# A change to a kernel

A Trainium2 kernel in raw Bass. Each change is traced through the code before it is run; then its result is given, and at the end why.

## The inputs

From the reference program:

~~~python
D_MODEL = 1024
BATCH = 1
SEQ = 256
DEPTH = 2
HEAD_DIM = 64
GROUP_W = D_MODEL // 4
MIX_W = 4 * GROUP_W
DIFF_HEADS = GROUP_W // HEAD_DIM
DIFF_QK_DIM = HEAD_DIM // 2
CONV_W = GROUP_W
CONV_KERNEL = 31
GMLP_HEADS = GROUP_W // HEAD_DIM
GMLP_W = GROUP_W
CHUNK = 128
FOX_HEADS = GROUP_W // HEAD_DIM
FOX_W = GROUP_W
D_FF = ((8 * D_MODEL // 3 + 127) // 128) * 128
Q_BLOCK = 128
N_MOD = 9
EPS = 1e-6
NEG_INF = -1e30
DIFF_Q0 = 0
DIFF_K0 = DIFF_Q0 + DIFF_HEADS * 2 * DIFF_QK_DIM
DIFF_V0 = DIFF_K0 + DIFF_HEADS * 2 * DIFF_QK_DIM
CONV0 = DIFF_V0 + DIFF_HEADS * HEAD_DIM
GMLP0 = CONV0 + 2 * CONV_W
FOX_Q0 = GMLP0 + 2 * GMLP_W
FOX_K0 = FOX_Q0 + FOX_W
FOX_V0 = FOX_K0 + FOX_W
FOX_F0 = FOX_V0 + FOX_W
IN_COLS = FOX_F0 + FOX_HEADS
HG_HEADS = 4
HG_DK = 128
HG_DV = 128
HG_WIDTH = HG_HEADS * HG_DK
HG_CHUNK = 64
AT_HEADS = 8
AT_KV_HEADS = 2
AT_HEAD_DIM = 64
AT_WIDTH = AT_HEADS * AT_HEAD_DIM
AT_KV_WIDTH = AT_KV_HEADS * AT_HEAD_DIM
WINDOW = 128
ATT_BLOCK = 128
def setup_inputs(seed=0):
    out = dict(first_inputs(seed))
    for name, value in second_inputs(seed + 1).items():
        if name != "x":
            out[name + "_2"] = value
    return out
def setup_inputs(seed=0):
    import zlib
    import numpy as np
    out = dict(_drawn_inputs(seed))
    spreads = {}
    factors = {'diff_qk_g': 5.321,
     'diff_out_g': 3.071,
     'conv_b': 4.621,
     'conv_norm_g': 3.65,
     'conv_norm_b': 8.0,
     'gmlp_norm_g': 7.01,
     'gmlp_norm_b': 8.0,
     'fox_qk_g': 8.0}
    for name, (base, spread) in spreads.items():
        noise = np.random.default_rng([zlib.crc32(name.encode()), seed]).standard_normal(out[name].shape)
        drawn = base * np.exp(spread * noise) if base else spread * noise
        out[name] = __import__('jax').numpy.asarray(drawn.astype(out[name].dtype))
    for name, factor in factors.items():
        out[name] = (out[name] * factor).astype(out[name].dtype)
    return out
~~~

## The kernel

This version passes the check below. Parts that the changes do not touch are left out, as marked.

~~~python
from contextlib import ExitStack
import concourse.bass as bass
from concourse import mybir
ALU = mybir.AluOpType
ACT = mybir.ActivationFunctionType
AX = mybir.AxisListType
F32 = mybir.dt.float32
F32R = mybir.dt.float32r
BF16 = mybir.dt.bfloat16
I32 = mybir.dt.int32
U8 = mybir.dt.uint8
P = 128
EPS = 1e-6
NEG = -1e30
GELU_A = 0.044715
GELU_B = -2.0 * 0.7978845608028654
LAM_INIT = (0.8 - 0.6, 0.8 - 0.6 * 0.7408182206817179)
MAGIC = 1597463007.0
# ... lines 19 to 24 stand in the diff
    def __call__(self, ins):
        ins.then_inc(self.sem, 1)
        self.k += 1
        self.eng.wait_ge(self.sem, self.k)
def program(nc, x, c, ada_w, ada_b, norm_g, ffn1_w_in, ffn1_w_out, ffn2_w_in, ffn2_w_out, w_in, w_out,
            diff_qk_g, diff_lambda, diff_out_g, conv_w, conv_b, conv_norm_g, conv_norm_b, gmlp_norm_g,
            gmlp_norm_b, gmlp_ws, gmlp_bs, fox_qk_g, fox_fb, norm_gains_2, w_ffn1_gate_2, w_ffn1_up_2,
            w_ffn1_down_2, w_in_2, hgrn_lower_bounds_2, hgrn_head_gain_2, attn_sinks_2, w_branch_hgrn_2,
            w_branch_attn_2, w_out_2, w_ffn2_gate_2, w_ffn2_up_2, w_ffn2_down_2, out):
    LAYERS, D, NADA = ada_w.shape
    S = x.shape[1]
    KC = D // P
    DFF = ffn1_w_out.shape[1]
    GROUPS = DFF // 256
    UNIT = 2048
    LOADED = 64
    CONVK = conv_w.shape[1]
# ... lines 42 to 45 left out
    with ExitStack() as ctx:
# ... lines 47 to 58 left out
        gain = sb("gain", [P, D])
# ... lines 60 to 63 left out
        rstat = sb("rstat", [P, 2, 4])
# ... lines 65 to 103 left out
        xs = u8[:, :].rearrange("p (a d) -> p a d", a=2)
        hid32 = u8[:, 0:512].rearrange("p (a f) -> p a f", a=2)
        prod = sq8[:, 0:512].rearrange("p (a f) -> p a f", a=2)
        rtmp = sq8[:, 0:1024].rearrange("p (f d) -> p f d", f=2)
        junk = sq8[:, 1024:2048].rearrange("p (f d) -> p f d", f=2)
        sig = sq8[:, 1536:2048].rearrange("p (a f) -> p a f", a=2)
# ... lines 110 to 164 left out
        ps = ctx.enter_context(nc.psum_tensor("ps", [P, 8, 512], F32))
        ACC, PVB, XT, HT, MB = 2, 5, 6, 6, 7
        def sem(name):
            return ctx.enter_context(nc.semaphore(name))
        raw_loaded = [sem(f"raw_loaded{i}") for i in range(3)]
        hi_done, lo_done, unit_used = sem("hi_done"), sem("lo_done"), sem("unit_used")
        x_loaded, c_loaded, out_stored = sem("x_loaded"), sem("c_loaded"), sem("out_stored")
        stage_loaded, smalls_loaded = sem("stage_loaded"), sem("smalls_loaded")
        ada0_loaded = [sem(f"ada0_loaded{i}") for i in range(6)]
        ada0_used = sem("ada0_used")
        adag_loaded, adag_used = sem("adag_loaded"), sem("adag_used")
        adam_loaded = [sem(f"adam_loaded{i}") for i in range(2)]
        adam_used = sem("adam_used")
        acc_zeroed, acc_init, accg_init = sem("acc_zeroed"), sem("acc_init"), sem("accg_init")
        mod_summed, mod_read = sem("mod_summed"), sem("mod_read")
        gate0_summed, gate0_read = sem("gate0_summed"), sem("gate0_read")
        gain_loaded, gate_loaded = sem("gain_loaded"), sem("gate_loaded")
        consts_ready, consts2_ready, dconsts_ready = sem("consts_ready"), sem("consts2_ready"), sem("dconsts_ready")
        ones_ready, bias_loaded = sem("ones_ready"), sem("bias_loaded")
        setup_turned, setup_kept = sem("setup_turned"), sem("setup_kept")
        cond_made, cond_turned, root0_made = sem("cond_made"), sem("cond_turned"), sem("root0_made")
        x0_made = [sem("x0_made0"), sem("x0_made1")]
        dve_step, pe_step, act_step, pool_step = sem("dve_step"), sem("pe_step"), sem("act_step"), sem("pool_step")
        sp_waited, pool_waited, dve_waited = sem("sp_waited"), sem("pool_waited"), sem("dve_waited")
# ... lines 189 to 195 stand in the diff
        tail_turned, tail_hidh, tail_hid = sem("tail_turned"), sem("tail_hidh"), sem("tail_hid")
        diag_ready, diag_used = sem("diag_ready"), sem("diag_used")
        ms_ready, y_ready = sem("ms_ready"), sem("y_ready")
        z_copied = [sem("z_copied0"), sem("z_copied1")]
        mix_names = ("convsig", "conv_in", "conv_done", "foxqk_sq", "foxqk_r", "foxqk", "diffqk_sq", "diffqk",
                     "fx", "fl", "foxcum", "scores", "scores_read", "nmax", "probs", "pnorm", "pturned", "pt",
                     "pv", "outh", "o", "gu_sq", "gu_t", "gu_e", "gu", "lnv", "lny", "gv", "gmix", "dout_sq",
                     "gmixed", "cmean", "cvar_sq", "cexp", "cy", "dout", "craw",
                     "sq", "lam", "sigm", "silu", "hz", "hz1", "hz2", "hz3", "hz4", "ld", "le", "lx", "lmm", "sunk", "esink",
                     "hpv", "hsq", "gates", "branch", "mixed", "mixh", "hcum", "taken", "hgs", "hfin", "att_read")
        s = {n: sem(n) for n in mix_names}
        def cols8(w, l, at, n=256):
            return w.rearrange("l (c p) n -> l p c n", p=P)[l, :, :, at:at + n]
        def half4(w, l, half, at):
            v = w.rearrange("l (h c p) n -> (l h) p c n", c=4, p=P)
            return v[2 * l + half:2 * l + half + 1, :, :, bass.ds(at, 256)].rearrange("l p c n -> p (l c) n")
# ... lines 212 to 295 left out
        def _(sp):
# ... lines 297 to 299 left out
            def load(L, k, pieces, i=0):
                sp.wait_ge(lo_done, L.unit(k, i) + 1)
                sp.sem_inc(sp_waited, 1)
# ... lines 303 to 329 left out
            for L in layers():
                for kind, j, k0 in parts(L.b):
                    n, l = L.sub(j), L.l
                    m = n + 1 if n < 5 else 0
                    if kind == "ffn":
# ... lines 335 to 345 left out
                        def tile_of(two, odd, t):
                            q = 3 * odd + t
                            sp.wait_ge(adam_used, 24 * (m - 1) + 6 * two + (q + 1))
                            sp.sem_inc(sp_waited, 1)
# ... lines 350 to 353 left out
                        def group(i, two=None, odd=0):
                            tiles = m and two is not None
# ... lines 356 to 362 left out
                            if n == 0 and two is None and i == 0:
# ... lines 364 to 366 left out
                            if n == 0 and two is not None:
                                sp.wait_ge(adag_used, 2 * two + (odd + 1))
                                sp.sem_inc(sp_waited, 1)
# ... lines 370 to 385 left out
                    def tiles(i):
                        for q in (2 * i - 6, 2 * i - 5):
                            if 0 <= q < 24:
                                sp.wait_ge(adam_used, 24 * (m - 1) + q + 1)
                                sp.sem_inc(sp_waited, 1)
# ... lines 391 to 422 left out
            for a in range(2):
                sp.wait_ge(h_ready, 4 * (SUBS - 1) + 2 * a + 2)
# ... lines 425 to 460 left out
        def _(pe):
# ... lines 462 to 486 left out
            for a in range(2):
                pe.wait_ge(xs_ready, 2 * a + 2)
                for kc in range(KC):
                    ins = pe.transpose(turned0(kc)[:, a * P:a * P + P], xs[:, a, kc * P:kc * P + P], ident[:, :])
# ... lines 491 to 497 left out
            def first_turn(L):
                pe.wait_ge(minus_ready, 1)
                for f in range(2):
# ... lines 501 to 503 left out
                    for hh in range(2):
                        pe.wait_ge(xh_ready, 2 * f + hh + 1)
                        for a in range(2):
                            for q in (2 * hh, 2 * hh + 1):
                                kc, tok = 4 * f + q, slice(a * P, a * P + P)
# ... lines 509 to 511 left out
                    for a in range(2):
                        for q in range(4):
                            kc, tok = 4 * f + q, slice(a * P, a * P + P)
# ... lines 515 to 543 left out
            def turn_x(n, a, f):
                pe.wait_ge(xs_ready, 4 * n + 2 * a + f + 1)
                if a:
                    pe.wait_ge(x_ready, 4 * n + f + 1)
                for q in range(4):
                    ins = pe.matmul(ps[:, XT + f, q * P:q * P + P],
                                    xs[:, a, 512 * f + q * P:512 * f + q * P + P], ident[:, :], is_transpose=True,
                                    start=(q == 0), stop=True, skip_group_check=True)
                ins.then_inc(xt_done, 1)
            def rest_x(n, a, f):
                pe.wait_ge(xh_ready, 4 * n + 2 * a + f + 1)
                pe.matmul(ps[:, XT + f, :], minus[:, :], xh[:, 4 * f:4 * f + 4, a * P:a * P + P], start=False, stop=True,
                          skip_group_check=True).then_inc(rest_done, 1)
            def ffn(L, n, j, k0):
                g0, h0, m = L.ffn(j) * GROUPS, L.ffn(j) * (GROUPS - 1), (n + 1 if n < 5 else 0)
                def gate_up(k, a, half):
                    wh, wl = as4(whi, k % 3), as4(wlo, k % 3)
                    t = slice(a * P, a * P + P)
# ... lines 562 to 566 left out
                def gate_up_first(k, a, half, part):
                    wh, wl = as4(whi, k % 3), as4(wlo, k % 3)
                    t = slice(a * P, a * P + P)
# ... lines 570 to 580 left out
                def turn_last(a):
                    pe.wait_ge(h32_ready, 2 * (g0 + GROUPS - 1) + a + 1)
                    for f in range(2):
                        ins = pe.transpose(ps[:, HT + a, f * P:f * P + P],
                                           hid32[:, a, f * P:f * P + P], ident[:, :])
                    ins.then_inc(tail_turned, 1)
                def turn_hid(g):
                    pe.wait_ge(h32_ready, 2 * (g0 + g) + 2)
                    for f in range(2):
                        for a in range(2):
                            ins = pe.transpose(ps[:, HT, f * S + a * P:f * S + a * P + P],
                                               hid32[:, a, f * P:f * P + P], ident[:, :])
                    ins.then_inc(ht_done, 1)
                def down(k, a, fs=(0, 1), last=False):
                    wh, wl = as2(whi, k % 3), as2(wlo, k % 3)
                    t = slice(a * P, a * P + P)
# ... lines 597 to 599 left out
                            ah, al = lasth[:, 2 * a + f, :], lastl[:, 2 * a + f, :]
                        for b in range(2):
                            ins = tok3(ps[:, ACC + 2 * a + b, :], ah, al,
                                       wh[:, f, 512 * b:512 * b + 512], wl[:, f, 512 * b:512 * b + 512],
                                       skip_group_check=True)
                    return ins
                def zero_sums():
                    for b in range(4):
                        pe.matmul(ps[:, ACC + b, :], zerow[:, :], zerow[:, 0:1].to_broadcast([P, 512]), start=True,
                                  stop=True, skip_group_check=True)
                if n:
                    turn_x(n, 0, 0)
                    split_ready(L, k0)
                    gate_up_first(k0, 0, 0, 0)
                    turn_x(n, 0, 1)
                    gate_up_first(k0, 0, 0, 1)
                    split_ready(L, k0 + 1)
# ... lines 617 to 625 stand in the diff
                else:
                    first_turn(L)
                    zero_sums()
                def group(i, k, g, sums=None, last=False):
                    if not isinstance(i, int):
                        k, g = k0, i
                    ki = 0 if isinstance(i, int) else i
                    between = sums or (lambda q: None)
                    split_ready(L, k + 2, ki)
                    pe.wait_ge(h32_ready, 2 * (g0 + g) + 1)
                    gate_up(k + 2, 0, 0)
                    between(0)
                    pe.wait_ge(h32_ready, 2 * (g0 + g) + 2)
                    gate_up(k + 2, 1, 0).then_inc(unit_used, 1)
                    between(1)
                    turn_hid(g)
                    split_ready(L, k + 3, ki)
# ... lines 643 to 692 left out
            def scores(L, st, q, k, base, width, gates=False):
# ... lines 694 to 700 left out
                for r0 in sorted({base(h)[0] for h in range(4)}):
                    if last is not None:
# ... lines 703 to 784 left out
            def mix1(L, n, j, k0):
# ... lines 786 to 825 left out
                def branch(q, order):
                    wh, wl = as4(whi, (at + q) % 3), as4(wlo, (at + q) % 3)
                    split_ready(L, at + q)
                    for r, kcs in order:
                        for kc in kcs:
                            if q >= 2:
                                ah, al = xh[:, kc, :], xl[:, kc, :]
                            elif kc < 2:
# ... lines 834 to 841 left out
                def project(u, a):
# ... lines 843 to 846 left out
                    t = slice(a * P, a * P + P)
# ... lines 848 to 902 left out
            def mix0(L, n, j, k0):
# ... lines 904 to 928 left out
                def project(e, a):
# ... lines 930 to 932 left out
                    t = slice(a * P, a * P + P)
# ... lines 934 to 1005 left out
        def _(act):
# ... lines 1007 to 1010 left out
            act.activation(csig[0:KC, :], craw[0:KC, :], ACT.Sigmoid).then_inc(act_setup, 1)
# ... lines 1012 to 1019 left out
                ins.then_inc(setup_kept, 1)
            def setup_exps():
                act.wait_ge(s["lam"], 1)
                act.activation(lamb[:, 4:8], lamb[:, 0:4], ACT.Exp)
                act.activation(lbt[:, 2:4, :], lbt[:, 0:2, :], ACT.Exp).then_inc(act_setup, 1)
            def setup_log():
                act.wait_ge(s["lam"], 2)
                act.activation(lbt[:, 5, :], lbt[:, 4, :], ACT.Ln).then_inc(act_setup, 1)
            def hi(L, k, i=0):
                act.wait_ge(raw_loaded[k % 3], LOADED * L.turn(k, i) + LOADED)
                act.wait_ge(unit_used, L.unit(k, i) + 1)
                if L.b == 0 and unit_form(L, k) == "F":
                    act.activation(as8(whi, k % 3)[:, :, 0:4], as8(raw, k % 3)[:, :, 0:4],
                                   ACT.Copy).then_inc(hi_done, 1)
                else:
                    act.activation(whi[:, k % 3, :], raw[:, k % 3, :], ACT.Copy).then_inc(hi_done, 1)
            def used(L, k, i=0):
# ... lines 1037 to 1042 stand in the diff
                if f == 0:
                    acc_ready(act, n, a)
                if a:
                    act.wait_ge(ysq_ready, 4 * (n - 6) + f + 1)
                    if n < SUBS - 1:
                        act.wait_ge(sq_ready, 4 * (n + 1) + f + 1)
                act.activation(junk[:, f, :], ps[:, ACC + 2 * a + f, :], ACT.Square, scale=scale,
                               accum_out=psq[:, 2 * a + f:2 * a + f + 1]).then_inc(ysq_ready, 1)
            def upper_x(n, a, f):
                act.wait_ge(xt_done, 4 * n + 2 * a + f + 1)
                act.activation(xh[:, 4 * f:4 * f + 4, a * P:a * P + P],
                               ps[:, XT + f, :].rearrange("p (c t) -> p c t", c=4), ACT.Copy).then_inc(xh_ready, 1)
            def lower_x(n, a, f):
                act.wait_ge(rest_done, 4 * (n - 1) + 2 * a + f + 1)
                act.activation(xl[:, 4 * f:4 * f + 4, a * P:a * P + P],
                               ps[:, XT + f, :].rearrange("p (c t) -> p c t", c=4), ACT.Copy).then_inc(x_ready, 1)
            def boundary(n, L, k0):
                post = n - 1 if n > 6 else None
                scale = 1.0 / 32 if (n - 1) % 3 == 1 else 1.0 / 16
                if post is not None:
                    post_square(post, 0, 0, scale)
                    post_square(post, 0, 1, scale)
                if n == SUBS:
# ... lines 1066 to 1071 stand in the diff
                    post_square(post, 1, 0, scale)
                    post_square(post, 1, 1, scale)
                hi(L, k0 + 1)
                upper_x(n, 0, 0)
                if PARTS[n % 3] == "mix":
                    upper_x(n, 0, 1)
                    lower_x(n, 0, 0)
# ... lines 1079 to 1096 stand in the diff
                    upper_x(n, 1, 1)
                    lower_x(n, 1, 0)
                else:
                    lower_x(n, 1, 0)
                    upper_x(n, 1, 1)
                lower_x(n, 1, 1)
            def first():
                act.wait_ge(x_loaded, 16)
                for a in range(2):
                    for f in range(2):
                        if a:
                            act.wait_ge(sq_ready, f + 1)
                        act.activation(junk[:, f, :], h[:, a, 512 * f:512 * f + 512], ACT.Square, scale=1.0 / 32,
                                       accum_out=ssq[:, 2 * a + f:2 * a + f + 1]).then_inc(sq_ready, 1)
                L = layers()[0]
                hi(L, 0)
                act.wait_ge(root0_made, 1)
                for a in range(2):
                    act.activation(xs[:, a, :], h[:, a, :], ACT.Copy, scale=rstat[:, a, 1:2]).then_inc(xs_ready, 2)
                def rounded(f):
                    for hh in range(2):
                        act.wait_ge(x0_made[f], hh + 1)
                        c = slice(2 * hh, 2 * hh + 2)
# ... lines 1120 to 1123 left out
                for q in range(4):
                    ins = act.activation(x0[:, q, :], ps[:, 2 + q // 2, (q % 2) * S:(q % 2) * S + S], ACT.Identity,
                                         bias=mod0[:, 0, 0, q:q + 1], scale=mod0[:, 0, 1, q:q + 1])
# ... lines 1127 to 1130 left out
                rounded(1)
            def summed(m, q):
                act.wait_ge(mod_summed, SUMS[m] + q + 1)
                if q < 2:
                    act.activation(shift[:, 512 * q:512 * q + 512], ps[:, sumb(m), :], ACT.Copy).then_inc(mod_read, 1)
                else:
                    act.activation(gate[:, m % 2, 512 * (q - 4):512 * (q - 4) + 512], ps[:, sumb(m), :], ACT.Copy,
                                   scale=1.0 if m % 3 == 1 else 0.5).then_inc(mod_read, 1)
            def gate0(q):
                act.wait_ge(gate0_summed, q + 1)
                act.activation(gate[:, 0, 512 * q:512 * q + 512], ps[:, MB, :], ACT.Copy,
                               scale=0.5).then_inc(gate0_read, 1)
            def ffn(L, n, j, k0):
                g0, h0, m = L.ffn(j) * GROUPS, L.ffn(j) * (GROUPS - 1), (n + 1 if n < 5 else 0)
                def sigmoid(g, a, k=0, i=0):
                    if a:
# ... lines 1147 to 1153 stand in the diff
                                   ACT.Copy).then_inc(hidh_ready, 1)
                def upper_last(a):
                    act.wait_ge(tail_turned, 2 * L.ffn(j) + a + 1)
                    act.activation(lasth[:, 2 * a:2 * a + 2, :],
                                   ps[:, HT + a, 0:S].rearrange("p (c t) -> p c t", c=2),
                                   ACT.Copy).then_inc(tail_hidh, 1)
                if n == 0:
                    hi(L, k0 + 2)
                sigmoid(0, 0)
                sigmoid(0, 1, k0 + 1)
                hi(L, k0 + 3)
                with act.Fori(0, GROUPS - 3) as i:
                    hi(L, k0 + 4, i)
                    upper(i)
                    hi(L, k0 + 5, i)
                    sigmoid(i + 1, 0)
# ... lines 1170 to 1204 left out
                if n < SUBS - 1:
                    hi(L, k + 9)
                upper_last(1)
            def rs(st, e, y, ms):
                act.wait_ge(ms_ready, e + 1)
                st(act.activation(y, ms, ACT.Ln, bias=epsc[:, 0:1]))
                act.activation(y, y, ACT.Exp, scale=-0.5).then_inc(y_ready, 1)
# ... lines 1212 to 1230 left out
            def mix1(L, n, j, k0):
# ... lines 1232 to 1236 left out
                def decay(n):
# ... lines 1238 to 1240 left out
                    act.activation(e[:, :, 0:b], e[:, :, 0:b], ACT.Exp, scale=-1.0)
# ... lines 1242 to 1260 left out
                st(act.activation(u8h[0], u8h[0], ACT.Exp, scale=-1.0))
# ... lines 1262 to 1271 left out
                st(act.activation(sq8h[0], sq8h[0], ACT.Exp, scale=-1.0))
# ... lines 1273 to 1275 left out
                act.activation(sq8h[1], HQ[:, :, :].rearrange("p h t -> p (h t)"), ACT.Sigmoid).then_inc(s["sigm"], 1)
# ... lines 1277 to 1311 left out
                act.activation(u8h[0], HG[:, :, :].rearrange("p h t -> p (h t)"), ACT.Sigmoid).then_inc(s["sigm"], 1)
                copied(L, 14)
                gb = GA[:, 8:16, :].rearrange("p c t -> p (c t)")
                act.activation(gb, gb, ACT.Sigmoid).then_inc(s["gates"], 1)
# ... lines 1316 to 1333 left out
                act.activation(ga, ga, ACT.Sigmoid).then_inc(s["gates"], 1)
# ... lines 1335 to 1344 left out
            def mix0(L, n, j, k0):
# ... lines 1346 to 1358 left out
                act.activation(zt["cg"], zt["cg"], ACT.Sigmoid, scale=-GELU_B).then_inc(s["gu_e"], 1)
# ... lines 1360 to 1364 left out
                st(act.activation(w, w, ACT.Exp, scale=-1.0))
# ... lines 1366 to 1378 left out
                copy(7, ACT.Sigmoid)
# ... lines 1380 to 1397 left out
                act.activation(zt["dq"], zt["dq"], ACT.Sigmoid, scale=-GELU_B).then_inc(s["gu_e"], 1)
# ... lines 1399 to 1414 left out
                act.activation(zt["cg"], zt["ca"], ACT.Square, scale=2.0).then_inc(s["sq"], 1)
# ... lines 1416 to 1422 left out
                act.activation(zt["cg"], zt["ca"], ACT.Sigmoid).then_inc(s["cexp"], 1)
# ... lines 1424 to 1435 left out
            boundary(SUBS, None, 0)
        @block.vector
        def _(dve):
            tt, ts, stt = dve.tensor_tensor, dve.tensor_scalar, dve.scalar_tensor_tensor
# ... lines 1440 to 1456 left out
            def root(w, low, high, eps):
                m, y, t = w[:, 0:1], w[:, 1:2], w[:, 2:3]
                st(stt(m, low, eps, high, ALU.add, ALU.add))
                ts(y.bitcast(I32), m.bitcast(I32), -0.5, MAGIC, ALU.mult, ALU.add)
                st(ts(w[:, 3:4], m, -0.5, None, ALU.mult))
                for _ in range(3):
                    st(stt(t, y, y, w[:, 3:4], ALU.mult, ALU.mult))
                    st(stt(y, t, 1.5, y, ALU.add, ALU.mult))
                return y
            dve.wait_ge(consts_ready, 1)
            ts(minus[:, :], ident[:, :], -1.0, None, ALU.mult).then_inc(minus_ready, 1)
            def ada_first(i):
# ... lines 1469 to 1475 left out
                stt(o, adaf[:, i % 6], condT[:, 0, k:k + 1], o, ALU.mult, ALU.add).then_inc(ada0_used, 1)
            def first_roots():
                dve.wait_ge(sq_ready, 4)
                m, y, u, half = (rstat[:, :, i] for i in range(4))
                two = ssq[:, :].rearrange("p (a f) -> p a f", a=2)
                st(stt(m, two[:, :, 0], EPS, two[:, :, 1], ALU.add, ALU.add))
                ts(y.bitcast(I32), m.bitcast(I32), -0.5, MAGIC, ALU.mult, ALU.add)
                st(ts(half, m, -0.5, None, ALU.mult))
                for _ in range(3):
                    st(tt(u, y, y, ALU.mult))
                    st(tt(u, u, half, ALU.mult))
                    st(stt(y, u, 1.5, y, ALU.add, ALU.mult))
                dve.sem_inc(root0_made, 1)
            def mod_columns(f):
                dve.wait_ge(mod_summed, 2 * f + 2)
                stt(mod0[:, f, 1, :], ps[:, 6 + f, 4:8], 1.0, condT[:, 1, 4 * f:4 * f + 4], ALU.add, ALU.mult)
                dve.tensor_copy(mod0[:, f, 0, :], ps[:, 6 + f, 0:4]).then_inc(mod_read, 2)
            def rest_first(f):
                for hh in range(2):
                    dve.wait_ge(xh_ready, 2 * f + hh + 1)
                    o = slice(4 * f + 2 * hh, 4 * f + 2 * hh + 2)
# ... lines 1497 to 1539 left out
            def level_masks(part):
# ... lines 1541 to 1549 left out
                for n in ((1,), (2, 3, 4), (5, 6, 7))[part]:
                    b = 1 << (n - 1)
                    st(ts(ge, xf, float(b), None, ALU.is_ge))
                    st(stt(hmask[:, n, :], xf, float(2 * b), ge, ALU.is_lt, ALU.mult))
            def lo(L, k, i=0):
                dve.wait_ge(hi_done, L.unit(k, i) + 1)
                if L.b == 0 and unit_form(L, k) == "F":
                    a = [as8(t, k % 3)[:, :, 0:4] for t in (wlo, raw, whi)]
                else:
                    a = [t[:, k % 3, :] for t in (wlo, raw, whi)]
                tt(a[0], a[1], a[2].bitcast(F32), ALU.subtract).then_inc(lo_done, 1)
            def used(L, k, i=0):
                dve.wait_ge(unit_used, L.unit(k, i) + 4)
            def newton(st, e, ms, y, t, r):
                dve.wait_ge(y_ready, e + 1)
                st(tt(t, y, y, ALU.mult))
                st(stt(t, ms, EPS, t, ALU.add, ALU.mult))
                st(ts(t, t, -0.5, 1.5, ALU.mult, ALU.add))
                st(tt(r, y, t, ALU.mult))
            def residual(n, a, f):
                if f == 0:
                    acc_ready(dve, n, a)
                o = ps[:, accb(n, a) + f, :]
                d = h[:, a, 512 * f:512 * f + 512]
                st(tt(rtmp[:, f, :], o, gate[:, n % 2, 512 * f:512 * f + 512], ALU.mult))
                tt(d, d, rtmp[:, f, :], ALU.add).then_inc(h_ready, 1)
            def post_scaled(n, a, f):
                dve.wait_ge(ysq_ready, 4 * (n - 6) + 2 * a + f + 1)
                if a:
                    dve.wait_ge(h_ready, 4 * n + f + 1)
                st(tt(rtmp[:, f, :], ps[:, ACC + 2 * a + f, :], gate[:, n % 2, 512 * f:512 * f + 512], ALU.mult))
            def post_root(n, a):
                return root(pstat[:, a, :], psq[:, 2 * a:2 * a + 1], psq[:, 2 * a + 1:2 * a + 2],
                            EPS if n % 3 == 1 else 4 * EPS)
            def post_residual(n, a, f, y):
                d = h[:, a, 512 * f:512 * f + 512]
                stt(d, rtmp[:, f, :], y, d, ALU.mult, ALU.add).then_inc(h_ready, 1)
            def finish(n, a):
                if n < 6:
                    residual(n, a, 0)
                    residual(n, a, 1)
                else:
                    post_scaled(n, a, 0)
                    post_scaled(n, a, 1)
                    y = post_root(n, a)
                    post_residual(n, a, 0, y)
                    post_residual(n, a, 1, y)
            def norm_root(n, a):
                dve.wait_ge(sq_ready, 4 * n + 2 * a + 2)
                root(rstat[:, a, :], ssq[:, 2 * a:2 * a + 1], ssq[:, 2 * a + 1:2 * a + 2], EPS)
            def gained(n, a, f):
                c = slice(512 * f, 512 * f + 512)
                return tt(xs[:, a, c], h[:, a, c], gain[:, c], ALU.mult)
            def scale_x(n, a, f):
                o = xs[:, a, 512 * f:512 * f + 512]
                c = slice(512 * f, 512 * f + 512)
                r = rstat[:, a, 1:2]
                if n < 6:
                    if f:
                        st(gained(n, a, f))
                    stt(o, o, r, shift[:, c], ALU.mult, ALU.add).then_inc(xs_ready, 1)
# ... lines 1611 to 1617 stand in the diff
                    return
                if n < 6:
                    dve.wait_ge(mod_read, SUMS[n] + 6)
                    gained(n, 0, 0)
                else:
                    dve.wait_ge(gate_loaded, 16 * (n - 5))
                norm_root(n, 0)
                scale_x(n, 0, 0)
                scale_x(n, 0, 1)
                lo(L, k0 + 1)
                finish(n - 1, 1)
                if n < 6:
                    gained(n, 1, 0)
                norm_root(n, 1)
                scale_x(n, 1, 0)
                scale_x(n, 1, 1)
            def summed(m, q):
                dve.wait_ge(mod_summed, SUMS[m] + q + 1)
                if q == 2:
                    dve.wait_ge(gain_loaded, 16 * m)
                c = slice(512 * (q - 2), 512 * (q - 2) + 512)
                stt(gain[:, c], ps[:, sumb(m), :], 1.0, gain[:, c], ALU.add, ALU.mult).then_inc(mod_read, 1)
# ... lines 1640 to 1647 left out
                dve.wait_ge(lo_done, 5)
                rest_first(1)
            def ada(m, q, two=0):
                at, k = q % 2, 2 * two + q // 3
                dve.wait_ge(adam_loaded[at], (16 * (12 * (m - 1) + q // 2 + 1)) + 48 * two)
                if q == 0:
                    dve.wait_ge(acc_init, 16 * m)
                dve.wait_ge(adam_used, 24 * (m - 1) + 6 * two + (q + 2))
                seg = acc[:, 1024 * (q % 3):1024 * (q % 3) + 1024]
                scalar = condT[:, 0, bass.ds(k, 1)]
                stt(seg, adam[:, at, :], scalar, seg, ALU.mult, ALU.add).then_inc(adam_used, 1)
            def ada_gate(k):
                dve.wait_ge(adag_loaded, 16 * k + 16)
                dve.wait_ge(accg_init, 16)
                dve.wait_ge(adag_used, k + 1)
                stt(accg, adag, condT[:, 0, bass.ds(k, 1)], accg, ALU.mult, ALU.add).then_inc(adag_used, 1)
# ... lines 1664 to 1673 stand in the diff
                       hidh[:, :, :].bitcast(F32).rearrange("p f t -> p (f t)"), ALU.subtract).then_inc(hid_ready, 1)
                def lower_last(a):
                    dve.wait_ge(tail_hidh, 2 * L.ffn(j) + a + 1)
                    c = slice(2 * a, 2 * a + 2)
                    tt(lastl[:, c, :], ps[:, HT + a, 0:S].rearrange("p (c t) -> p c t", c=2),
# ... lines 1679 to 1684 stand in the diff
                    tiles = m and two is not None
                    lo(L, k0 + 4, i)
                    if tiles:
                        ada(m, 3 * odd, two)
                    lower(i)
                    lo(L, k0 + 5, i)
                    product(i + 1, 0)
                    if tiles:
                        ada(m, 3 * odd + 1, two)
                    product(i + 1, 1)
                    if tiles:
                        ada(m, 3 * odd + 2, two)
                    lo(L, k0 + 6, i)
                    if n == 0 and two is not None:
                        ada_gate(2 * two + odd)
                if m:
# ... lines 1701 to 1736 left out
                if n < SUBS - 1:
# ... lines 1738 to 1745 left out
            def logits(L, st, a, tile, mask, scale, g=None):
                dve.wait_ge(s["scores"], seq(L, ROUNDS, a + 1))
                stt(tile[:, :, 0:P], sc0, scale, mask[:, 0:P].unsqueeze(1).to_broadcast([P, 4, P]), ALU.mult, ALU.add)
                stt(tile[:, :, P:3 * P], sc1, scale, mask[:, P:3 * P].unsqueeze(1).to_broadcast([P, 4, 2 * P]),
                    ALU.mult, ALU.add).then_inc(s["scores_read"], 1)
                dve.wait_ge(s["scores_read"], seq(L, ROUNDS, a + 1))
                if g is not None:
                    for h in range(4):
                        ins = stt(tile[:, h, :], dist[:, :], -(2.0 ** -(4 * g + h + 1)), tile[:, h, :], ALU.mult, ALU.add)
# ... lines 1755 to 1757 left out
                if g is not None:
# ... lines 1759 to 1763 left out
            def sums_of(L, st, a, g=None):
                dve.wait_ge(s["probs"], seq(L, ROUNDS, a + 1))
                if g is not None:
# ... lines 1767 to 1776 left out
            def take(L, n):
# ... lines 1778 to 1781 left out
                else:
                    dve.sem_inc(dve_waited, 1)
                    dve.copy_predicated(AT[:, 0:8, :], hmask[:, n:n + 1, :].to_broadcast([P, 8, P]),
                                        stat2.rearrange("p (a t) -> p a t", a=8)).then_inc(s["taken"], 1)
            def mix1(L, n, j, k0):
# ... lines 1787 to 1826 left out
                def mixed(half):
                    c = 4 - 4 * half
                    for p in range(2):
                        dve.wait_ge(s["mixh"], 4 * l + 2 * half + p + 1)
                        o = slice(c + 2 * p, c + 2 * p + 2)
# ... lines 1832 to 1841 left out
                st(stt(u8h[1], hf, 0.0, u8h[0], ALU.min, ALU.subtract))
                tt(u8h[0], u8h[1], hf, ALU.subtract).then_inc(s["hz1"], 1)
                dve.wait_ge(s["hz1"], l + 1)
                for h in range(4):
                    seg = slice(h * S, h * S + S)
# ... lines 1847 to 1854 left out
                for b in range(8):
                    seg = slice((b % 2) * P, (b % 2) * P + P)
                    dve.tensor_tensor_scan(HC[:, b // 2, seg], ones_row[:, :], HF[:, b // 2, seg], 0.0, ALU.mult, ALU.add)
                dve.wait_ge(s["hz2"], l + 1)
                dve.sem_inc(dve_waited, 1)
# ... lines 1860 to 1916 left out
                st(stt(hf, hf, prm[:, HGN + l:HGN + l + 1], root_r, ALU.mult, ALU.mult))
# ... lines 1918 to 1933 left out
            def mix0(L, n, j, k0):
# ... lines 1935 to 1943 left out
                def head_norm(e, y, gains, names, done):
                    newton(st, L.event(e), stat2, y, u8h[1], u8h[0])
                    for i, name in enumerate(names):
                        ins = stt(zt[name], zt[name], gains[:, 2 * l + i:2 * l + i + 1], u8[:, 512 * i:512 * i + 512],
# ... lines 1948 to 1962 left out
                dve.sem_inc(dve_waited, 1)
# ... lines 1964 to 1970 left out
                for _ in range(3):
                    st(tt(tmp, y, y, ALU.mult))
                    st(tt(tmp, tmp, half, ALU.mult))
                    st(stt(y, tmp, 1.5, y, ALU.add, ALU.mult))
# ... lines 1975 to 1986 left out
                st(stt(f, f, 0.0, w, ALU.min, ALU.subtract))
# ... lines 1988 to 2039 left out
                stt(s0f[:, 1024:1536], ps[:, 7, :], dog[:, l:l + 1], s0f[:, 512:1024], ALU.mult,
# ... lines 2041 to 2051 left out
                stt(ca2, mean, -4.0, ca2, ALU.mult, ALU.add).then_inc(s["craw"], 1)
# ... lines 2053 to 2073 left out
            boundary(SUBS, None, 0)
        @block.gpsimd
        def _(pool):
            st = Steps(pool, pool_step)
            def until(sem_, value):
                pool.wait_ge(sem_, value)
                pool.sem_inc(pool_waited, 1)
# ... lines 2081 to 2093 left out
            for k in range(2):
                until(lo_done, 3 + k)
                until(hi_done, k + 1)
# ... lines 2097 to 2103 left out
            def next_gain(n):
                until(xs_ready, 4 * n + 4)
# ... lines 2106 to 2108 left out
                pool.dma_start(gain[:, :], src.rearrange("o d -> (o d)").partition_broadcast(P)
                               ).then_inc(gain_loaded, 16)
                if b:
                    pool.dma_start(gate[:, m % 2, :],
                                   norm_gains_2[l, 2 * j + 1:2 * j + 2].rearrange("o d -> (o d)").partition_broadcast(P)
                                   ).then_inc(gate_loaded, 16)
            def diagonals(l):
                for d in range(TAPS):
                    ch, tap = divmod(d, CONVK)
                    if d >= RING:
                        pool.wait_ge(diag_used, TAPS * l + d - (RING - 1))
                    w = prm[:, CW + 62 * l + 2 * tap + ch:CW + 1 + 62 * l + 2 * tap + ch]
                    pool.tensor_scalar(diag[d % RING], ident[:, :], w, 0.0, ALU.mult, ALU.add).then_inc(diag_ready, 1)
            def late_consts():
                st(pool.memset(wmask[:, :], 0.0))
                for at in (0, 2 * P):
                    st(pool.affine_select(out=wmask[:, at:at + P], in_=wmask[:, at:at + P], compare_op=ALU.is_ge,
                                          fill=NEG, base=0, pattern=[[-1, P]], channel_multiplier=1))
                st(pool.affine_select(out=wmask[:, P:2 * P], in_=wmask[:, P:2 * P], compare_op=ALU.is_gt, fill=NEG,
                                      base=0, pattern=[[1, P]], channel_multiplier=-1))
                st(pool.iota(iot2[:, 0:P], pattern=[[-1, P]], base=0, channel_multiplier=1))
                st(pool.iota(iot2[:, P:3 * P], pattern=[[-1, 2 * P]], base=P, channel_multiplier=1))
                st(pool.tensor_copy(dist[:, :], iot2[:, 0:3 * P]))
# ... lines 2132 to 2140 stand in the diff
                if n == 5:
                    late_consts()
_INS = ["x", "c", "ada_w", "ada_b", "norm_g", "ffn1_w_in", "ffn1_w_out", "ffn2_w_in", "ffn2_w_out", "w_in", "w_out",
        "diff_qk_g", "diff_lambda", "diff_out_g", "conv_w", "conv_b", "conv_norm_g", "conv_norm_b", "gmlp_norm_g",
        "gmlp_norm_b", "gmlp_ws", "gmlp_bs", "fox_qk_g", "fox_fb", "norm_gains_2", "w_ffn1_gate_2", "w_ffn1_up_2",
        "w_ffn1_down_2", "w_in_2", "hgrn_lower_bounds_2", "hgrn_head_gain_2", "attn_sinks_2", "w_branch_hgrn_2",
        "w_branch_attn_2", "w_out_2", "w_ffn2_gate_2", "w_ffn2_up_2", "w_ffn2_down_2"]
def kernel(**inputs):
    import numpy as _np
    import concourse.bacc as _bacc
    from concourse import mybir as _mybir
    from concourse.bass_utils import run_bass_kernel_spmd as _run
    nc = _bacc.Bacc("TRN2", target_bir_lowering=False, num_devices=1)
    arrays, args = {}, []
    for name in _INS:
        a = _np.ascontiguousarray(inputs[name])
        arrays[f"in_{name}_dram"] = a
# ... lines 2158 to 2163 left out
~~~

## The check

Each version is built for the chip and then run in the instruction-level simulator with its race detector on. The run must end, and the outputs must be finite and agree with the reference within bounds. A version can fail by a data race, a semaphore race, a deadlock, NaN or inf, wrong values, a read of memory that it has not written, or a refusal by the build. The simulator fills memory that was never written with NaN and refuses most reads of bytes that still belong to an earlier tile.

## Change 1, to the kernel above

~~~diff
--- before.py
+++ after.py
@@ -19,6 +19,7 @@
 PARTS = ("ffn", "mix", "ffn")
 SUBS = 12
 EVENTS = (4, 1)
+LAZY = (6, 8, 9, 11)
 class Steps:
     def __init__(self, eng, sem):
         self.eng, self.sem, self.k = eng, sem, 0
@@ -189,7 +190,7 @@
         act_setup = sem("act_setup")
         acc_done, h_ready, sq_ready, ysq_ready = sem("acc_done"), sem("h_ready"), sem("sq_ready"), sem("ysq_ready")
         xs_ready, xt_done, xh_ready, x_ready = sem("xs_ready"), sem("xt_done"), sem("xh_ready"), sem("x_ready")
-        rest_done, minus_ready = sem("rest_done"), sem("minus_ready")
+        rest_done, minus_ready, r_ready = sem("rest_done"), sem("minus_ready"), sem("r_ready")
         gu_ready, sig_ready = sem("gu_ready"), sem("sig_ready")
         prod_ready, h32_ready = sem("prod_ready"), sem("h32_ready")
         ht_done, hidh_ready, hid_ready = sem("ht_done"), sem("hidh_ready"), sem("hid_ready")
@@ -617,9 +618,12 @@
                     gate_up_first(k0 + 1, 0, 1, 0)
                     gate_up_first(k0 + 1, 0, 1, 1).then_inc(gu_ready, 1)
                     turn_x(n, 1, 0)
-                    zero_sums()
+                    if n != 6:
+                        zero_sums()
                     gate_up_first(k0, 1, 0, 0)
                     turn_x(n, 1, 1)
+                    if n == 6:
+                        zero_sums()
                     gate_up_first(k0, 1, 0, 1).then_inc(unit_used, 1)
                     gate_up_first(k0 + 1, 1, 1, 0)
                     gate_up_first(k0 + 1, 1, 1, 1).then_inc(unit_used, 1)
@@ -1037,6 +1041,8 @@
                 act.wait_ge(unit_used, L.unit(k, i) + 4)
             def square(n, a, f):
                 act.wait_ge(h_ready, 4 * (n - 1) + 2 * a + f + 1)
+                if a and n in LAZY:
+                    act.wait_ge(sq_ready, 4 * n + f + 1)
                 act.activation(junk[:, f, :], h[:, a, 512 * f:512 * f + 512], ACT.Square, scale=1.0 / 32,
                                accum_out=ssq[:, 2 * a + f:2 * a + f + 1]).then_inc(sq_ready, 1)
             def post_square(n, a, f, scale):
@@ -1066,6 +1072,29 @@
                     post_square(post, 1, 0, scale)
                     post_square(post, 1, 1, scale)
                     return
+                if n in LAZY:
+                    if post is None:
+                        square(n, 0, 0)
+                    hi(L, k0 + 1)
+                    if post is not None:
+                        square(n, 0, 0)
+                    upper_x(n, 0, 0)
+                    if post is not None:
+                        post_square(post, 1, 0, scale)
+                    lower_x(n, 0, 0)
+                    square(n, 0, 1)
+                    if post is not None:
+                        post_square(post, 1, 1, scale)
+                    upper_x(n, 0, 1)
+                    lower_x(n, 0, 1)
+                    hi(L, k0 + 2)
+                    upper_x(n, 1, 0)
+                    square(n, 1, 0)
+                    lower_x(n, 1, 0)
+                    square(n, 1, 1)
+                    upper_x(n, 1, 1)
+                    lower_x(n, 1, 1)
+                    return
                 square(n, 0, 0)
                 square(n, 0, 1)
                 if post is not None:
@@ -1079,18 +1108,12 @@
                     lower_x(n, 0, 1)
                     square(n, 1, 0)
                     square(n, 1, 1)
-                elif post is None:
+                else:
                     lower_x(n, 0, 0)
                     square(n, 1, 0)
                     upper_x(n, 0, 1)
                     square(n, 1, 1)
                     lower_x(n, 0, 1)
-                else:
-                    lower_x(n, 0, 0)
-                    upper_x(n, 0, 1)
-                    square(n, 1, 0)
-                    lower_x(n, 0, 1)
-                    square(n, 1, 1)
                 hi(L, k0 + 2)
                 upper_x(n, 1, 0)
                 if PARTS[n % 3] == "mix":
@@ -1147,7 +1170,13 @@
                         act.wait_ge(unit_used, L.unit(k, i) + 4)
                     else:
                         act.wait_ge(gu_ready, g0 + g + 1)
-                    act.activation(sig[:, a, :], ps[:, a, 0:256], ACT.Sigmoid).then_inc(sig_ready, 1)
+                    if n not in LAZY:
+                        act.activation(sig[:, a, :], ps[:, a, 0:256], ACT.Sigmoid).then_inc(sig_ready, 1)
+                        return
+                    if isinstance(g, int) and g == 0:
+                        act.wait_ge(r_ready, 2 * LAZY.index(n) + a + 1)
+                    act.activation(sig[:, a, :], ps[:, a, 0:256], ACT.Sigmoid,
+                                   scale=rstat[:, a, 1:2]).then_inc(sig_ready, 1)
                 def upper(g):
                     act.wait_ge(ht_done, h0 + g + 1)
                     act.activation(hidh[:, :, :].rearrange("p f t -> p (f t)"), ps[:, HT, :],
@@ -1611,7 +1640,32 @@
                 else:
                     dve.wait_ge(gain_loaded, 16 * n)
                     stt(o, h[:, a, c], r, gain[:, c], ALU.mult, ALU.mult).then_inc(xs_ready, 1)
+            def lazy_boundary(n, L, k0):
+                dve.wait_ge(gate_loaded, 16 * (n - 5))
+                dve.wait_ge(gain_loaded, 16 * n)
+                for a in range(2):
+                    if n > 6:
+                        post_scaled(n - 1, a, 0)
+                        post_scaled(n - 1, a, 1)
+                        y = post_root(n - 1, a)
+                    for f in range(2):
+                        if n > 6:
+                            post_residual(n - 1, a, f, y)
+                        else:
+                            residual(n - 1, a, f)
+                        if a == 0:
+                            dve.wait_ge(h_ready, 4 * (n - 1) + f + 1)
+                            gained(n, 0, f).then_inc(xs_ready, 1)
+                    if a == 0:
+                        lo(L, k0 + 1)
+                token_root(n, 0)
+            def token_root(n, a):
+                norm_root(n, a)
+                dve.sem_inc(r_ready, 1)
             def boundary(n, L, k0):
+                if n in LAZY:
+                    lazy_boundary(n, L, k0)
+                    return
                 finish(n - 1, 0)
                 if n == SUBS:
                     finish(n - 1, 1)
@@ -1664,10 +1718,19 @@
             def ffn(L, n, j, k0):
                 g0, h0, m = L.ffn(j) * GROUPS, L.ffn(j) * (GROUPS - 1), (n + 1 if n < 5 else 0)
                 def product(g, a):
+                    r = rstat[:, a, 1:2]
                     dve.wait_ge(sig_ready, 2 * (g0 + g) + (a + 1))
-                    tt(prod[:, a, :], ps[:, a, 0:256], sig[:, a, :], ALU.mult).then_inc(prod_ready, 1)
+                    if n in LAZY:
+                        ins = stt(prod[:, a, :], ps[:, a, 0:256], r, sig[:, a, :], ALU.mult, ALU.mult)
+                    else:
+                        ins = tt(prod[:, a, :], ps[:, a, 0:256], sig[:, a, :], ALU.mult)
+                    ins.then_inc(prod_ready, 1)
                     dve.wait_ge(prod_ready, 2 * (g0 + g) + (a + 1))
-                    tt(hid32[:, a, :], prod[:, a, :], ps[:, a, 256:512], ALU.mult).then_inc(h32_ready, 1)
+                    if n in LAZY:
+                        ins = stt(hid32[:, a, :], prod[:, a, :], r, ps[:, a, 256:512], ALU.mult, ALU.mult)
+                    else:
+                        ins = tt(hid32[:, a, :], prod[:, a, :], ps[:, a, 256:512], ALU.mult)
+                    ins.then_inc(h32_ready, 1)
                 def lower(g):
                     dve.wait_ge(hidh_ready, h0 + g + 1)
                     tt(hidl[:, :, :].rearrange("p f t -> p (f t)"), ps[:, HT, :],
@@ -1679,6 +1742,8 @@
                        lasth[:, c, :].bitcast(F32), ALU.subtract).then_inc(tail_hid, 1)
                 lo(L, k0 + 2)
                 product(0, 0)
+                if n in LAZY:
+                    token_root(n, 1)
                 product(0, 1)
                 lo(L, k0 + 3)
                 def group(i, two=None, odd=0):
@@ -2132,9 +2197,20 @@
                 st(pool.iota(iot2[:, 0:P], pattern=[[0, P]], base=0, channel_multiplier=1))
                 st(pool.iota(iot2[:, P:2 * P], pattern=[[1, P]], base=0, channel_multiplier=0))
                 pool.drain().then_inc(consts2_ready, 1)
-            for n in range(SUBS - 1):
+            def gained(n):
+                until(gain_loaded, 16 * n)
+                until(xs_ready, 4 * n + 2)
+                for f in range(2):
+                    until(h_ready, 4 * (n - 1) + 2 + f + 1)
+                    c = slice(512 * f, 512 * f + 512)
+                    pool.tensor_tensor(xs[:, 1, c], h[:, 1, c], gain[:, c], ALU.mult).then_inc(xs_ready, 1)
+            for n in range(SUBS):
                 if n < 5:
                     start_sums(n)
+                if n in LAZY:
+                    gained(n)
+                if n == SUBS - 1:
+                    break
                 next_gain(n)
                 if n in (1, 4):
                     diagonals(n // 3)
~~~

### Trace

1. Hunks in order.
 - `LAZY = (6, 8, 9, 11)`, and a new semaphore `r_ready`.
 - PE `zero_sums` (banks 2 to 5) moves behind `turn_x(n, 1, 1)` for n = 6.
 - ACT `square` gains a `sq_ready` wait; a lazy boundary reorders ACT; the non-lazy else branch is merged.
 - ACT `sigmoid` takes `scale=rstat[:, a, 1:2]` and waits on `r_ready`.
 - DVE gets `lazy_boundary` and `token_root`; `product` multiplies by r twice; `token_root(n, 1)` sits between the first two products.
 - Pool gets `gained(n)`, writing `xs[:, 1]`, and its loop runs to SUBS with a break.

2. Values. All LAZY n give n%3 of 0 or 2, so `PARTS` is "ffn". xs becomes h·gain without r. The gate and up sums have tokens in partitions, so r is a per-partition scalar. `sig` is sigmoid(r·G), `prod` is (G·r)·sig and `hid32` is prod·r·U: the same function as before. Each `stt` has one PSUM tensor and a [P,1] SBUF scalar, which is legal by the Trainium skill's PSUM page. Pool's `tensor_tensor` touches only `xs`, `h` and `gain`, all SBUF.

3. `xs_ready` at n=6. DVE brings it to 25 and 26 with `gained(n, 0, f).then_inc(xs_ready, 1)`. Pool runs `until(xs_ready, 4 * n + 2)` = 26, then brings it to 27 and 28. Could increments of two engines meet one wait? Pool's come only after 26. The next DVE increment belongs to boundary 7, behind the PE sums that needed 28. `next_gain(6)` waits for 28, so both engines have finished reading `gain` before its DMA. At n=11 the values are 45 to 48 and the loop breaks before `next_gain`. Closed.

4. Pool's inputs. `until(gain_loaded, 16 * n)` is met by `next_gain(n - 1)`. `until(h_ready, 4 * (n - 1) + 2 + f + 1)` is 23 and 24 at n=6, exactly `residual(5, 1, f)`. Old users of `xs[:, 1]` lie behind the DVE chain that raised `h_ready`. `hid32` is `u8[:, 0:512]`, outside `xs[:, 1]` (1024 to 2047). The DMA into `gate[:, m % 2, :]` follows 28, hence the last read of the old gate. Closed.

5. `zero_sums` against ACC readers. For n>6, `turn_x(n, 1, 0)` waits for `xs_ready` 4n+3, so Pool saw `h_ready` 4(n-1)+3. That comes from `post_residual(n-1, 1, 0)`, and both `post_scaled(n - 1, a, ...)` calls stand before it; each in turn waited for its `post_square`. Banks 2 to 5 are therefore free. For n=6, `residual(5, 1, 0)` raises 23 before `residual(5, 1, 1)` reads its bank, so 27 would not suffice. The moved call stands after `turn_x(6, 1, 1)`, which waits for 28, hence `h_ready` 24. Until then PE writes only the gate sums in bank 0 or 1 and the XT banks 6 and 7. Closed by that move.

6. Semaphores of `square` and `post_square`. At n=8, post=7: `post_square(7, 0, f)` raises `ysq_ready` to 5 and 6. `square(8, 0, 0)` raises `sq_ready` to 33, `post_square(7, 1, 0)` waits for 33, `square(8, 0, 1)` raises 34, and `post_square(7, 1, 1)` waits for 34. `square(8, 1, f)` waits for 33+f and for `h_ready` 31+f, which DVE raises after reading `ysq_ready`. Junk slices are thus rewritten only after their last write finished. `ssq` columns 2 and 3 stay until `token_root(n, 1)` reads them; the next writer waits for `h_ready` of the following boundary.

7. Does `sigmoid(0, 0)` collide with `square(n, 1, 1)`? `sig[:, 0]` is `sq8[:, 1536:1792]`, inside `junk[:, 1]` (1536 to 2047). Formerly `xs_ready` for a=1 implied `sq_ready` 4n+4. Now `r_ready` at 2·index+1 implies only 4n+2, and `token_root(n, 1)` follows the product that needs this sigmoid. The other path is `upper_x(n, 1, 1)`, issued after the square, whose `xh_ready` 4n+4 gates `rest_x(n, 1, 1)`; its `rest_done` gates `lower_x(n, 1, 1)`, which precedes the sigmoid. The Trainium skill's PSUM page makes ScalarE a strict FIFO queue and ties an engine-attached increment to completion; the printed kernel likewise signals two activations by one increment, in `setup_exps`. So by the time `lower_x` starts, the square is done. Closed by the `rest_done` wait, with some reliance on that in-order completion.

8. `r_ready` counts. DVE is the only incrementer, two per LAZY entry: 1 and 2 at n=6, 7 and 8 at n=11. `root` ends with `st(...)`, so y has landed before `sem_inc`. `sigmoid(0, 0)` waits for 2·index+1, raised at the end of `lazy_boundary`. `sigmoid(0, 1)` waits for 2·index+2, raised after `product(0, 0)`, which needs only `sigmoid(0, 0)`. There is no cycle. Loop calls pass `i + 1`, not the integer 0, and need no wait as r stays fixed. The next write of `rstat` follows the products that consumed these sigmoids.

9. Deadlock walk at n=8. ACT does two post squares, then `hi(k0+1)`. DVE needs those squares, raises `h_ready` 29 and 30, writes `xs[:, 0]`, and does `lo(k0+1)`, whose `hi` came earlier. ACT `square(8, 0, 0)` needs 29; `upper_x(8, 0, 0)` needs PE's first turn; `post_square(7, 1, 0)` needs old sums; `lower_x(8, 0, 0)` needs PE's rest product on the k0 path. `square(8, 0, 1)` needs 30, then `post_square(7, 1, 1)` frees DVE for a=1. Nothing up to there depends on `h_ready` 31. PE's `turn_x(8, 0, 1)` needs only `xs_ready` 34, and its k0+1 work needs the `lo` already placed. For a=1, Pool supplies `xs_ready`, ACT takes upper, square, lower, square, upper, lower, agreeing with PE's order. The body of `gate_up_first` is left out, but the former else branch also had lower(1,0) before upper(1,1).

10. DVE scratch. At n=6 `residual(5, 1, 0)` rewrites `rtmp[:, 0]`; its last reader raised 21, and DVE waited for 21 before `gained(6, 0, 0)`. For n>6 `post_scaled` has its own `h_ready` wait when a=1. `prod` overlaps `rtmp`, but `token_root(n, 0)` puts several completed steps after `post_residual`. In `product`, the second `stt` follows the `prod_ready` wait. The earlier `gate_loaded` wait, 16 at n=6, is served by `next_gain(5)`, which needs only boundary 5. Closed.

11. Forecast. The riskiest new access is `sig` over `junk[:, 1]` in `sigmoid(0, 0)`, closed by the `xh_ready` to `rest_done` chain; next is `zero_sums` at n=6, closed by its new place behind `turn_x(6, 1, 1)`. Counts, values and orders agree, so a pass is expected; what remains is the unseen body of `gate_up_first`.

Verdict before the run: it passes the check (chance of passing: 83 in 100).

### Result

The version passed the check.

## Why change 1 passed

A near version failed with a data race:

~~~text
PsumBankConflict: PSUM bank conflict (core 0): PE WRITE(ps) and the earlier DVE READ(ps) both use PSUM bank 5, partitions 0-31, and nothing orders them: the earlier instruction is DVE instruction #964 and engine PE is only synchronized with DVE instructions through #963.
Prior Instruction I-13046 : DVE TensorTensor out=[dt.float32@sq8_set+512:[[2048, 128], [1, 512]]] in=[dt.float32@ps_set+2560:[[4096, 128], [1, 512]], dt.float32@gate_set+1536:[[2048, 128], [1, 512]]] op=AluOpType.mult  update:S[dve_step]++1
[cut]
~~~

From that version to this one:

~~~diff
--- before.py
+++ after.py
@@ -619,7 +619,10 @@
                     gate_up_first(k0 + 1, 0, 1, 1).then_inc(gu_ready, 1)
                     turn_x(n, 1, 0)
-                    zero_sums()
+                    if n != 6:
+                        zero_sums()
                     gate_up_first(k0, 1, 0, 0)
                     turn_x(n, 1, 1)
+                    if n == 6:
+                        zero_sums()
                     gate_up_first(k0, 1, 0, 1).then_inc(unit_used, 1)
                     gate_up_first(k0 + 1, 1, 1, 0)
~~~

The riskiest place is bank 5 at the boundary to n = 6. `residual` handles f = 0 and f = 1 in turn, so `h_ready` reaches 23 before `residual(5, 1, 1)` has read its bank. Pool's `gained` waits for 23, writes `xs[:, 1, 0:512]` and raises `xs_ready` to 27; only its second trip waits for 24 before raising 28.

In the near version `zero_sums()` followed `turn_x(6, 1, 0)`, which waits for 27. The message shows the consequence: DVE #964 reads `ps` at offset 2560, which is 5 · 512, with gate offset 1536, which is `gate[:, 1, 512:]`, and writes `sq8` at 512, which is `rtmp[:, 1, :]`. These operands would also fit the `post_scaled(7, 1, 1)` multiply, but the two versions differ only at n = 6, so this is the multiply of `residual(5, 1, 1)`, and PE was ordered only through #963.

The passing version calls `zero_sums()` for n = 6 after `turn_x(n, 1, 1)`. That waits for 28, hence 24, which the add raises after the multiply's `st` wait. For lazy n > 6 both `post_scaled` reads precede the first `post_residual`, so the earlier place suffices.

The rule is in the message: nothing may leave a PE write and a DVE read of one bank and one 32-partition quadrant unordered. The Trainium skill's PSUM page states the hardware error behind it.

The trace in hindsight. The forecast was right. Step 5 decided it: it derived that `h_ready` 23 precedes the bank read, that 27 "would not suffice", and that 28 implies 24; the near run bears out the first two, and the pass the third. No step's conclusion is false, but step 5's "only the gate sums" leaves out the up sums; by the reads in `product` they lie in bank 0 or 1, so banks 2 to 5 are still untouched. Step 5's remark on what PE writes before the moved call and step 9's PE order rest partly on the left-out body of `gate_up_first`. Step 7 leans on in-order completion of ScalarE; the simulator's pass settles that doubt for the checker only. The pass also settles the unseen body for the checker.

To carry over. When the engine that feeds a PE wait changes and signals half tiles, check which half's signal follows the last read of every PSUM bank that the PE next overwrites, separately for each way the sums are read out.
